# A change to a kernel

A Trainium2 kernel in raw Bass. Each change is traced through the code before it is run; then its result is given, and at the end why.

## The inputs

From the reference program:

~~~python
D_MODEL = 1024
BATCH = 1
SEQ = 128
DEPTH = 2
DEC_BATCH = 1
DEC_SEQ = 512
PAST_LEN = 128
GRID_W = 64
N_BRANCH = 3
BRANCH_W = D_MODEL // 2
HY_ORDER = 2
HY_WIDTH = BRANCH_W
HY_POS_BANDS = 16
HY_POS_DIM = 1 + 2 * HY_POS_BANDS
HY_FILT_HIDDEN = 64
HY_DECAY_TARGET = 1e-2
HY_FAST_DECAY = 0.3
HY_SLOW_DECAY = 1.5
NA_HEADS = 8
NA_HEAD_DIM = BRANCH_W // NA_HEADS
NA_WIN_ROWS = 8
NA_WIN_COLS = 16
DA_HEADS = 8
DA_HEAD_DIM = BRANCH_W // (2 * DA_HEADS)
DA_V_DIM = 2 * DA_HEAD_DIM
D_FF = -(-(8 * D_MODEL) // (3 * 256)) * 256
IN_W = 3 * HY_WIDTH + 3 * BRANCH_W + 3 * BRANCH_W + N_BRANCH * D_MODEL
ROPE_BASE = 10000.0
EPS = 1e-6
Q_BLOCK = 128
NEG_INF = -1e30
kernel_name = 'hybrid_diffusion_trunk_step'
~~~

The reference program's inputs, by name, type and shape:

~~~text
x_prompt: float32 [1, 128, 1024]
x_sample: float32 [1, 512, 1024]
cache_na_k: float32 [1, 2, 128, 8, 64]
cache_na_v: float32 [1, 2, 128, 8, 64]
cache_da_k: float32 [1, 2, 128, 8, 64]
cache_da_v: float32 [1, 2, 128, 8, 64]
c: float32 [1, 1024]
c_ctx: float32 [1024]
w_ada: float32 [2, 1024, 6144]
b_ada: float32 [2, 6144]
norm_mix: float32 [2, 1024]
norm_ffn: float32 [2, 1024]
w_in: float32 [2, 1024, 7680]
hy_conv_w: float32 [2, 3, 1536]
hy_conv_b: float32 [2, 1536]
hy_filt_w1: float32 [2, 33, 64]
hy_filt_b1: float32 [2, 64]
hy_filt_w2: float32 [2, 64, 64]
hy_filt_b2: float32 [2, 64]
hy_filt_w3: float32 [2, 64, 2048]
hy_filt_freq: float32 [2, 64]
hy_bias: float32 [2, 2, 512]
na_rpb: float32 [2, 8, 15, 31]
da_lambda: float32 [2, 4, 32]
da_subln: float32 [2, 64]
w_lift: float32 [2, 3, 512, 1024]
w_out: float32 [2, 1024, 1024]
w_ffn_in: float32 [2, 1024, 5632]
w_ffn_out: float32 [2, 2816, 1024]
norm_final: float32 [1024]
~~~

## The kernel

This version passes the check below. Parts that the changes do not touch are left out, as marked.

~~~python
import math
from contextlib import ExitStack
import numpy as np
import concourse.bass as bass
from concourse import mybir
F32 = mybir.dt.float32
F32R = mybir.dt.float32r
BF16 = mybir.dt.bfloat16
ALU = mybir.AluOpType
ACT = mybir.ActivationFunctionType
AX = mybir.AxisListType.X
DEPTH = 2
D = 1024
KD = D // 128
C = 128
L = 512
T = C + L
HALF = T // 2
# ... lines 19 to 21 left out
HEADS = 8
# ... lines 23 to 26 left out
KF = DFF // 128
KFH = KF // 2
# ... lines 29 to 32 left out
DA_SCALE = 32 ** -0.5
TW = T + 2
LAT0 = C + 1
N_UHY, N_NA, N_DA, N_MERGE, N_OUT = 12, 12, 12, 36, 8
N_FIN, N_FOUT = 2 * KFH, KFH
S_UHY = 0
S_NA = S_UHY + N_UHY
S_DA = S_NA + N_NA
S_MERGE = S_DA + N_DA
S_LAST = S_MERGE + 24
S_OUT = S_MERGE + N_MERGE
S_FFN = S_OUT + N_OUT
STRIPS = S_FFN + 2 * (N_FIN + N_FOUT)
# ... lines 46 to 56 left out
P_BADA, P_NMIX, P_NFFN, P_CW, P_CB, P_HB, P_END = 0, 48, 56, 64, 100, 112, 120
R_SUB, R_LAM, R_LI, R_END = 0, 64, 192, 194
W_LA, W_LB, W_CA, W_CB, W_EPS, W_M0, W_H0, W_END = 0, 1, 2, 3, 4, 5, 9, 11
def build(nc, a):
    ctx = ExitStack()
    with ctx:
# ... lines 63 to 65 left out
        def keep(name, shape, dt):
            size = int(np.prod(shape[1:])) * (2 if dt == BF16 else 4)
            t = nc.alloc_sbuf_tensor_at(name, list(shape), dt, offset=top[0])
            top[0] += -(-size // 32) * 32
            return t
# ... lines 71 to 73 left out
        whi = [keep(f"whi{i}", [128, KD, 128], F32R) for i in range(2)]
        wlo = [nc.alloc_sbuf_tensor_at(f"wlo{i}", [128, KD, 128], F32R, offset=off_raw + 4096 * i) for i in range(3)]
        ident = keep("ident", [128, 128], F32)
        identb = keep("identb", [128, 128], BF16)
        ones = keep("ones", [128, 128], F32)
# ... lines 79 to 81 left out
        wcol = keep("wcol", [128, W_END], F32)
        pars = keep("pars", [128, DEPTH, P_END], F32)
        reps = keep("reps", [128, DEPTH, R_END], F32)
        nfin = keep("nfin", [128, KD], F32)
        mod = keep("mod", [128, 48, 2], F32)
        amod = keep("amod", [128, 2, KD, 2], F32)
        mraw = keep("mraw", [128, 2 * N_ADA], F32)
        linvs = keep("linvs", [128, DEPTH, 16], F32)
        mx = keep("mx", [128, 4], F32)
        sums = keep("sums", [128, 2, 40], F32)
        rsum = keep("rsum", [128, 2, 40], F32)
        sum2, rsum2 = (t[:, :, :].rearrange("p a n -> p (a n)") for t in (sums, rsum))
# ... lines 94 to 99 stand in the diff
            off = base + int(round(kib * 1024))
            assert off % 4 == 0 and off + size <= nc.sbuf_usable_end, (name, off + size)
            return nc.alloc_sbuf_tensor_at(name, list(shape), dt, offset=off)
        hhi = at("hhi", 0, [128, KD, T], F32R)
        hlo = at("hlo", 20, [128, KD, T], F32R)
# ... lines 105 to 126 left out
        ada = [[at(f"ada{s}{i}", k + 4 * i, [128, D]) for i in range(ADA_SLOTS[s])]
               for s, k in enumerate((144.25, 140, 136.5))]
        cond = [at(f"cond{s}", k, [128, 2, D]) for s, k in enumerate((92, 81, 124.5))]
# ... lines 130 to 138 stand in the diff
        yhy_lo = at("yhy_lo", 40, [128, KB, T], F32R)
        zt = at("zt", 101.5, [128, NT, BW])
# ... lines 141 to 175 left out
        mghi = at("mghi", 111.5, [128, KD, T], F32R)
        mglo = at("mglo", 131.5, [128, KD, T], F32R)
        sig = [at(f"sig{i}", 91 + 2.5 * i, [128, T]) for i in range(2)]
        macc = at("macc", 96, [128, 2, T])
        ahi = at("ahi", 57.5, [128, KFH, T], F32R)
        alo = at("alo", 86, [128, KFH, T], F32R)
        silu = [at(f"silu{i}", 114.5 + 2.5 * i, [128, T]) for i in range(2)]
        gact = [at(f"gact{i}", 119.5 + 2.5 * i, [128, T]) for i in range(2)]
        xo = at("xo", 57.5, [128, KD, T])
        PS = ctx.enter_context(nc.psum_tensor("PS", [128, 8, 512], F32))
# ... lines 186 to 189 left out
        def pair(p):
            return PS[:, 2 * p:2 * p + 2, 0:HALF]
        def halves(ap):
            return ap.rearrange("p (h n) -> p h n", h=2)
# ... lines 194 to 199 left out
        s_xin = sem("x_in")
# ... lines 201 to 205 left out
        w_split = sem("strip_split")
        w_used = sem("strip_used")
# ... lines 208 to 210 left out
        s_out = sem("outputs_out")
# ... lines 212 to 220 left out
        s_spev = sem("spectrum_kept")
# ... lines 222 to 226 left out
        s_modr = sem("mod_ready")
        s_sq = sem("squares")
        s_ssa = sem("squares_added")
        s_ss = sem("square_sums")
        s_rt = sem("root")
        s_t = sem("normed")
        s_hi = sem("h_hi")
        s_h = sem("h_ready")
        s_u = sem("uhy_sum")
        s_uraw = sem("uhy_raw")
        s_uconv = sem("uhy_conv")
        s_zeo = sem("z_folded")
# ... lines 239 to 244 left out
        s_zb = sem("z_bias")
        s_zn = sem("z_next")
        s_yhi = sem("yhy_hi_done")
        s_yhy = sem("yhy_done")
        s_nq = sem("na_qk_sum")
        s_nqe = sem("na_qk_kept")
        s_nv = sem("na_v_sum")
# ... lines 252 to 263 left out
        s_dq = sem("da_qk_sum")
        s_dqe = sem("da_qk_raw")
        s_drope = sem("da_rope")
        s_dv = sem("da_v_sum")
        s_dve = sem("da_v_kept")
        s_dcache = sem("da_cache_in")
        s_lamv = sem("lambda_dots")
        s_lame = sem("lambda_exp")
# ... lines 272 to 279 left out
        s_dss = sem("da_square_sums")
        s_dsr = sem("da_root")
        s_don = sem("da_out_normed")
# ... lines 283 to 293 left out
        s_lused = sem("lift_used")
        s_gate = sem("gate_sum")
        s_sig = sem("gate_sigmoid")
        s_macc = sem("merged")
        s_mhi = sem("merged_hi")
        s_mg = sem("merged_done")
        s_o = sem("out_sum")
        s_x = sem("x_added")
        s_fi = sem("ffn_in_sum")
        s_silu = sem("ffn_silu")
        s_gact = sem("ffn_product")
        s_ahi = sem("ffn_hi")
        s_act = sem("ffn_act")
        s_f = sem("ffn_out_sum")
# ... lines 308 to 318 stand in the diff
        def steps_before(n):
            return min(5 * n, 40) + max(0, (312 * (min(n, 40) - 8)) // 32)
        def halves_in(steps):
            g, r = divmod(steps, 48)
            return 8 * g + (r // 8 if r < 32 else 4 + (r - 32) // 4)
        def nth(lay, s, n):
            return lay * per[s.num] + n
# ... lines 326 to 333 left out
        def _(sp):
# ... lines 335 to 342 left out
            for dst, src in ((pars[:, :, :], a["par"]), (reps[:, :, :], a["rep"]), (ident[:, :], a["ident"]),
                             (identb[:, :], a["identb"]), (maskb[:, :, :], a["maskb"]), (ropec[:, :], a["ropec"]),
                             (ropes[:, :], a["ropes"]), (nfin[:, :], a["nfin"])):
                sp.dma_start(dst, src).then_inc(s_const, 16)
            def ada_load(m):
                j = m % ADA_SLOTS[0]
                if m >= ADA_SLOTS[0]:
                    sp.wait_ge(ada_used[0], m - ADA_SLOTS[0] + 1)
                sp.dma_start(ada[0][j][:, :], a["w_ada"][0, m]).then_inc(ada_in[0][j], 16)
            def strip_load(n):
                if n >= 3:
                    sp.wait_ge(w_used, n - 1)
                sp.dma_start(wraw[n % 3][:, :, :].rearrange("p k n -> p (k n)"), a["w_strips"][n]).then_inc(w_in[n % 3], 16)
            for m in range(ADA_SLOTS[0]):
                ada_load(m)
            sp.dma_start(x[:, :, :], a["x_in"]).then_inc(s_xin, 16)
            for n in range(3):
                strip_load(n)
            for m in range(ADA_SLOTS[0], N_ADA1):
# ... lines 362 to 371 stand in the diff
                raw, hi, lo = (w[:, :, :].rearrange("p k n -> p (k n)") for w in (wraw[n % 3], whi[n % 2], wlo[n % 3]))
                if n in HI_ON_ACT:
# ... lines 374 to 380 stand in the diff
                nc.gpsimd.tensor_tensor(lo, raw, hi, ALU.subtract).then_inc(w_split, 1)
        @block.tensor
        def _(pe):
            def tiles_of(lay, idx, work, ready=None):
                n = lay * STRIPS + idx
# ... lines 386 to 393 stand in the diff
                            ins = pe.matmul(out[:, h, :], w[:, kt, :], mv[:, h * HALF:(h + 1) * HALF],
                                            start=start and m == 0, stop=stop and m == 2)
                            if t == m == h == 0:
# ... lines 397 to 402 stand in the diff
            def v_strips(lay, idx0, done):
                for s in range(4):
                    n = lay * STRIPS + idx0 + s
                    pe.wait_ge(w_split, n + 1)
                    for kk in range(2):
                        k = 2 * s + kk
                        wv = [w[:, 4 * kk:4 * kk + 4, :] for w in (whi[n % 2], wlo[n % 3])]
                        for i in range(NT):
                            for m, (hp, w) in enumerate(((hhi, wv[0]), (hhi, wv[1]), (hlo, wv[0]))):
                                ins = pe.matmul(PS[:, i, :], hp[:, k, i * 128:(i + 1) * 128], w,
                                                start=(k == 0 and m == 0), stop=(k == KD - 1 and m == 2))
# ... lines 414 to 425 stand in the diff
                    pe.wait_ge(s_fsin, lay + 1)
                for h in range(2):
                    ins = pe.matmul(PS[0:HID, 2 * lay + h, 0:HALF], w[:, :],
                                    src[0:w.shape[0], h * HALF:(h + 1) * HALF], start=True, stop=True)
# ... lines 430 to 453 left out
            def filter_spectra(lay, o, half):
                u = 2 * lay + o
                pe.wait_ge(s_heo, 2 * u + half + 1)
                for n in (range(N_A, 12) if half else range(N_A)):
# ... lines 458 to 463 left out
                    for r, i in enumerate(tiles):
                        if fc == 0:
                            w = {"A": cctab[:, :], "B": cstab[:, :], "alt": cstab[:, 0:1]}[kind]
                        else:
                            cols = slice((fc - 1) * 128, fc * 128) if kind != "alt" else slice(0, 1)
# ... lines 469 to 485 left out
            filter_spectra(0, 1, 1)
            filter_spectra(1, 0, 0)
# ... lines 488 to 505 stand in the diff
                        if i == 0:
                            if o == 0:
                                pe.wait_ge(s_uconv, nth(lay, s_uconv, 4))
                                pe.wait_ge(s_uraw, nth(lay, s_uraw, 12))
                            else:
                                pe.wait_ge(s_zn, nth(lay, s_zn, 4))
                        else:
                            pe.wait_ge(s_zeo, nth(lay, s_zeo, 4 * o + 4))
                        for c in range(KB):
                            src = uhy[:, c, 0:128] if i == 0 else \
# ... lines 516 to 720 left out
                for mp in range(4):
                    for m in range(2):
                        g = 2 * mp + m
                        if g >= 2:
                            pe.wait_ge(s_sig, nth(lay, s_sig, g - 1))
                        tiles_of(lay, S_LAST + 3 * mp + m, h_work(2 + m, s_gate))
                    if mp == 0:
                        pe.wait_ge(s_yda, nth(lay, s_yda, 5))
                    else:
                        pe.wait_ge(s_lused, nth(lay, s_lused, 2 * mp))
# ... lines 731 to 793 stand in the diff
                    act.wait_ge(ada_used[s], n - ADA_SLOTS[s] + 1)
                act.dma_start(ada[s][j][:, :], a["w_ada"][lm]).then_inc(ada_in[s][j], 16)
            for lay in range(DEPTH):
                for dst, src in ((fw1[lay][:, :], a["fw1"][lay]), (fw2[lay][:, :], a["fw2"][lay]),
                                 (fvec[lay][:, :], a["fvec"][lay])):
                    act.dma_start(dst, src).then_inc(s_fpar, 16)
# ... lines 800 to 810 left out
            def keep_spectrum(lay, o, n):
# ... lines 812 to 821 left out
                if kind == "alt":
                    act.drain()
                    st = hst[first % N_HST]
                    A(st[0:1, :], ps[0:1, :], ACT.Copy, scale=0.5 / (L if fc else C)).then_inc(s_spev, 1)
                    part = 2
                else:
# ... lines 828 to 833 left out
                    st = hst[first % N_HST]
# ... lines 835 to 838 left out
                    ins.then_inc(s_spev, 1)
                act.wait_ge(s_spev, g + 1)
                act.dma_start(spectra[lay, o, fc, :, part, :], st[:, :]).then_inc(s_spout[first % N_HST], 16)
            for lay in range(DEPTH):
                for o in range(2):
                    for n in range(12):
                        keep_spectrum(lay, o, n)
                        if lay == o == 1:
# ... lines 847 to 858 stand in the diff
            act.wait_ge(s_csd, 16)
# ... lines 860 to 879 stand in the diff
                        act.wait_ge(s_uconv, nth(lay, s_uconv, n - 1))
                    r = rawu[n % 2]
                    g = grid(r[:, LAT0 + 1:LAT0 + 1 + L])
                    p0, p1 = pair((n + 3) % 4)[:, 0, :], pair((n + 3) % 4)[:, 1, :]
                    A(r[:, 1:1 + C], p0[:, 0:C], ACT.Copy)
                    A(g[:, 0], rows_of(p0[:, C:C + 128]), ACT.Copy)
                    A(g[:, 1, 0:4], rows_of(p0[:, C + 128:HALF]), ACT.Copy)
                    A(g[:, 1, 4:8], rows_of(p1[:, 0:64]), ACT.Copy)
                    A(g[:, 2:4], p1[:, 64:HALF].rearrange("p (b r c) -> p b r c", b=2, c=BLK),
                      ACT.Copy).then_inc(s_uraw, 1)
                for o in range(2):
# ... lines 891 to 904 left out
                    for c in range(KB):
# ... lines 906 to 909 left out
                        A(ztmp[c % 2][:, 0:T + 1], uhy[:, c, 0:T + 1], ACT.Copy,
                          scale=pars[:, lay, P_HB + 4 * o + c:P_HB + 4 * o + c + 1]).then_inc(s_zb, 1)
# ... lines 912 to 998 left out
                def early_sigmoid(e):
# ... lines 1000 to 1002 left out
                    m, cols = r // 2, slice(r % 2 * HALF, (r % 2 + 1) * HALF)
# ... lines 1004 to 1013 left out
                for n in range(41):
# ... lines 1015 to 1020 left out
                    ready = halves_in(steps_before(n) + 2 * (steps_before(n + 1) - steps_before(n)) // 3)
# ... lines 1022 to 1025 left out
                A(ssq[:, :], ssq[:, :], ACT.Sqrt, bias=wcol[:, W_EPS:W_EPS + 1],
                  scale=1.0 / 64).then_inc(s_dsr, 1)
# ... lines 1028 to 1033 left out
                for qb in range(NT):
                    act.wait_ge(s_doT, nth(lay, s_doT, qb + 1))
                    A(yda_hi[:, :, qb * 128:(qb + 1) * 128], PS[:, qb % 2, :].rearrange("p (c n) -> p c n", c=KB),
                      ACT.Copy).then_inc(s_dyhi, 1)
                early_out(3)
                for i in range(4):
                    for m in range(2):
                        g = i * 2 + m
                        act.wait_ge(s_gate, nth(lay, s_gate, g + 1))
                        if g >= 2:
                            act.wait_ge(s_lused, nth(lay, s_lused, g - 1))
                        A(halves(sig[m][:, :]), pair(2 + m), ACT.Sigmoid).then_inc(s_sig, 1)
                    for m in range(2):
                        act.wait_ge(s_macc, nth(lay, s_macc, i * 2 + m + 1))
                        A(mghi[:, 2 * i + m, :], macc[:, m, :], ACT.Copy).then_inc(s_mhi, 1)
                    if i < 3:
# ... lines 1050 to 1063 stand in the diff
                        act.wait_ge(s_fi, nth(lay, s_fi, c + 1))
                        if c >= 2:
                            act.wait_ge(s_gact, nth(lay, s_gact, c - 1))
                        A(halves(silu[j % 2][:, :]), pair(2 * (j % 2)), ACT.Silu).then_inc(s_silu, 1)
                        act.wait_ge(s_gact, nth(lay, s_gact, c + 1))
                        A(ahi[:, j, :], gact[j % 2][:, :], ACT.Copy).then_inc(s_ahi, 1)
                        for k in range(2 * c + 8, 2 * c + 10) if f else range(c + 3, c + 4):
                            if c and k < len(late):
                                ada_load(2, LATE0[lay] + k, late[k])
                    if f == 0:
# ... lines 1074 to 1105 stand in the diff
                for c in range(2):
                    dve.drain()
                    ins = V.tensor_tensor_reduce(adap[s][:, :], ada[s][j][:, :], cond[s][:, c, :], 1.0, 0.0,
                                                 ALU.mult, ALU.add, mraw[:, 2 * m + c:2 * m + c + 1])
                ins.then_inc(ada_used[s], 1)
            def modulation(lay, m0, m1):
                dve.drain()
                V.tensor_tensor(mod[:, m0:m1, :], mraw[:, 2 * m0:2 * m1].rearrange("p (m s) -> p m s", s=2),
# ... lines 1114 to 1116 left out
            def norm_scale(lay, w):
                g = pars[:, lay, P_NMIX + 8 * w:P_NMIX + 8 * w + 8].unsqueeze(2).broadcast_to([128, KD, 2])
                V.scalar_tensor_tensor(amod[:, w], mod[:, 24 * w + 8:24 * w + 16, :], 1.0, g,
                                       ALU.add, ALU.mult).then_inc(s_modr, 1)
# ... lines 1121 to 1200 left out
                ada_dot(0, m, m)
            dve.wait_ge(s_const, 16 * 8)
# ... lines 1203 to 1214 stand in the diff
                    V.tensor_tensor(zeo[:, c, 0, :], lo, hi, ALU.add)
                    V.tensor_tensor(zeo[:, c, 1, :], lo, hi, ALU.subtract).then_inc(s_zeo, 1)
                for n in range(12):
                    dve.wait_ge(s_uraw, nth(lay, s_uraw, n + 1))
                    r, u = rawu[n % 2], uhy[:, n, 0:T + 1]
                    V.tensor_scalar(u, r[:, 1:T + 2], par[:, P_CW + 12 + n:P_CW + 13 + n],
                                    par[:, P_CB + n:P_CB + n + 1], ALU.mult, ALU.add)
# ... lines 1222 to 1224 left out
                    V.scalar_tensor_tensor(u, r[:, 2:T + 3], par[:, P_CW + 24 + n:P_CW + 25 + n], u,
                                           ALU.mult, ALU.add).then_inc(s_uconv, 1)
                    if n < 4:
                        fold(n)
                for o in range(2):
# ... lines 1230 to 1241 left out
                    for c in range(KB):
# ... lines 1243 to 1247 left out
                        lo, hi = t[:, LAT0:LAT0 + 256], t[:, LAT0 + 511:LAT0 + 255:-1]
# ... lines 1249 to 1389 left out
                for n in range(41):
# ... lines 1391 to 1396 left out
                    ready = halves_in(steps_before(n) + 2 * (steps_before(n + 1) - steps_before(n)) // 3)
# ... lines 1398 to 1418 left out
                for qb in range(NT):
                    dve.wait_ge(s_dyhi, nth(lay, s_dyhi, qb + 1))
                    cols = slice(qb * 128, (qb + 1) * 128)
                    V.tensor_tensor(yda_lo[:, :, cols], PS[:, qb % 2, :].rearrange("p (c n) -> p c n", c=KB),
                                    yda_hi[:, :, cols], ALU.subtract).then_inc(s_yda, 1)
                for i in range(4):
                    for m in range(2):
                        g = i * 2 + m
                        dve.wait_ge(s_lift, nth(lay, s_lift, g + 1))
                        dve.wait_ge(s_sig, nth(lay, s_sig, g + 1))
                        dve.wait_ge(s_back, nth(lay, s_back, 16 * (i + 1)))
                        V.tensor_tensor(halves(sig[m][:, :]), halves(sig[m][:, :]), pair(m), ALU.mult)
                        dve.drain()
                        V.tensor_tensor(macc[:, m, :], macc[:, m, :], sig[m][:, :], ALU.add).then_inc(s_lused, 1)
                        dve.drain().then_inc(s_macc, 1)
                    for m in range(2):
# ... lines 1435 to 1454 stand in the diff
                    if done == 0:
                        dve.wait_ge(s_cond[1], 16 * (lay + 1))
                    ada_dot(2, LATE0[lay] + done, m)
                    if done == KD - 1:
                        modulation(lay, N_ADA2, N_ADA)
                    if done == len(late) - 1 > KD:
# ... lines 1461 to 1463 left out
                for f in range(2):
                    for j in range(KFH):
# ... lines 1466 to 1468 left out
                        V.tensor_tensor(halves(gact[j % 2][:, :]), halves(silu[j % 2][:, :]), pair(2 * (j % 2) + 1),
                                        ALU.mult).then_inc(s_gact, 1)
                        dve.wait_ge(s_ahi, nth(lay, s_ahi, c + 1))
                        V.tensor_tensor(alo[:, j, :], gact[j % 2][:, :], ahi[:, j, :],
                                        ALU.subtract).then_inc(s_act, 1)
                        for _ in range(1 + f):
# ... lines 1475 to 1481 stand in the diff
                            for _ in range(2):
                                if done < len(late):
                                    late_dot()
# ... lines 1485 to 1502 stand in the diff
    for bits in (10, 10):
        scale = 2.0 ** (bits - math.ceil(math.log2(rest)))
        part = math.floor(rest * scale) / scale
        parts.append(part)
# ... lines 1507 to 1590 left out
    def cols(w, c0, k=KD):
# ... lines 1592 to 1661 left out
~~~

## The check

Each version is built for the chip and then run in the instruction-level simulator with its race detector on. The run must end, and the outputs must be finite and agree with the reference within bounds. A version can fail by a data race, a semaphore race, a deadlock, NaN or inf, wrong values, a read of memory that it has not written, or a refusal by the build. The simulator fills memory that was never written with NaN and refuses most reads of bytes that still belong to an earlier tile. The race detector takes semaphore waits and drains, with what follows from them, as order. Queue order serves between TensorE's matmuls and transposes, except in the row-tile case below; on another engine it does not order a compute instruction's write after an earlier compute instruction's read, whatever the distance. It also counts as data races, when nothing orders them, two engines on one PSUM bank and 32-partition quadrant, reads included; two matmuls from different row tiles of one tiling mode into one bank and quadrant; and two Pool instructions in which different Q7 cores both read or both write the same 16 partitions, the cores being counted from each operand's start partition. A wait on an engine's compute instruction covers its earlier compute instructions. Most reads of SBUF or PSUM bytes last written under another tensor's name are refused, padding included.

## Change 1, to the kernel above

~~~diff
--- before.py
+++ after.py
@@ -94,6 +94,7 @@
         coef = keep("coef", [128, 4], F32)
         lamt = keep("lamt", [128, 72], F32)
         ssq = keep("ssq", [128, 40], F32)
+        early = keep("early", [128, 1], F32)
         base = top[0]
         def at(name, kib, shape, dt=F32):
             size = int(np.prod(shape[1:])) * (2 if dt == BF16 else 4)
@@ -130,9 +131,8 @@
         adap = [at(f"adap{s}", k, [128, D]) for s, k in enumerate((130.5, 97, 132.5))]
         csig = at("csig", 40, [128, 2, D])
         sq = [at(f"sq{i}", 40 + 2.5 * i, [128, T]) for i in range(2)]
-        hf = [at(f"hf{i}", 40 + 2.5 * i, [128, T]) for i in range(2)]
         rstd = at("rstd", 45, [128, T])
-        tn = [at(f"tn{i}", 47.5 + 2.5 * i, [128, T]) for i in range(2)]
+        tn = [at(f"tn{i}", 47.5 + 2.5 * i, [128, T]) for i in range(3)]
         ssum = at("ssum", 47.5, [128, T])
         uhy = at("uhy", 40, [128, 12, TW])
         zeo = at("zeo", 92, [128, KB, 2, L // 2])
@@ -308,11 +308,11 @@
         s_xf = sem("x_ffn_added")
         s_xo = sem("y_normed")
         per = {s.num: n for n, sems in (
-            (1, (s_nv, s_dv, s_lamv, s_lame, s_dss, s_dsr, s_don)), (2, (s_modr, s_ss, s_rt)),
+            (1, (s_nv, s_dv, s_lamv, s_lame, s_dss, s_dsr, s_don)), (2, (s_modr,)), (4, (s_ss, s_rt)), (9, (s_o, s_x)), (17, (s_f, s_xf)), (18, (s_sq, s_ssa)),
             (4, (s_yhi, s_yhy)), (5, (s_nve, s_no, s_noT, s_nyhi, s_yna, s_dve, s_doT, s_dyhi, s_yda)),
-            (8, (s_zeo, s_zb, s_zn, s_nq, s_nqe, s_dq, s_dqe, s_drope, s_macc, s_mhi, s_mg, s_o, s_x)),
+            (8, (s_zeo, s_zb, s_zn, s_nq, s_nqe, s_dq, s_dqe, s_drope, s_macc, s_mhi, s_mg)),
             (10, (s_ztm, s_zt, s_z, s_y, s_inv)), (12, (s_u, s_uraw, s_uconv)),
-            (16, (s_sq, s_ssa, s_t, s_hi, s_h, s_f, s_xf)),
+            (32, (s_t, s_hi, s_h)),
             (22, (s_fi, s_silu, s_gact, s_ahi, s_act)), (32, (s_hgate, s_hsig, s_hlift, s_hlused)), (8, (s_lift, s_lused, s_gate, s_sig)), (32, (s_dcache,)),
             (40, (s_ns, s_nm, s_np, s_nt, s_npt, s_npv, s_ds, s_dm, s_dp, s_da, s_dt, s_dpt, s_dpv, s_do)),
             (48, (s_ncache,)), (64, (s_ko,)), (80, s_hld), (112, (s_tab,)), (64, (s_spill, s_back))) for s in sems}
@@ -362,10 +362,13 @@
                 ada_load(m)
             for n in range(3, DEPTH * STRIPS):
                 strip_load(n)
-            for k in range(KD):
-                sp.wait_ge(s_xo, k + 1)
-                sp.dma_start(a["y"][:, k, :], xo[:, k, :]).then_inc(s_out, 16)
-            sp.wait_ge(s_out, 16 * KD)
+            for k in (0, 4):
+                sp.wait_ge(s_xo, k + 4)
+                sp.dma_start(a["y"][:, k:k + 4, 0:HALF], xo[:, k:k + 4, 0:HALF]).then_inc(s_out, 16)
+            for k in range(0, KD, 2):
+                sp.wait_ge(s_xo, KD + k + 2)
+                sp.dma_start(a["y"][:, k:k + 2, HALF:T], xo[:, k:k + 2, HALF:T]).then_inc(s_out, 16)
+            sp.wait_ge(s_out, 16 * 6)
         @block.gpsimd
         def _(pool):
             for n in range(DEPTH * STRIPS):
@@ -374,7 +377,12 @@
                     pool.wait_ge(w_hi, n - HI_ON_ACT.start + 1)
                 else:
                     pool.wait_ge(w_in[n % 3], 16 * (n // 3 + 1))
-                    if n >= 2:
+                    lay, idx = divmod(n, STRIPS)
+                    if idx == S_FFN + 1:
+                        pool.wait_ge(s_o, nth(lay, s_o, 9))
+                    elif idx == S_UHY + 1 and lay:
+                        pool.wait_ge(s_f, nth(lay - 1, s_f, 17))
+                    elif n >= 2:
                         pool.wait_ge(w_used, n)
                     nc.gpsimd.tensor_scalar(hi, raw, 1.0, None, ALU.mult)
                     pool.drain()
@@ -386,8 +394,8 @@
                 wh, wl = whi[n % 2], wlo[n % 3]
                 pe.wait_ge(w_split, n + 1)
                 for t, (kt, hi, lo, p, start, stop, done) in enumerate(work):
-                    if ready is not None:
-                        pe.wait_ge(s_h, ready + kt + 1)
+                    if ready is not None and ready(t) is not None:
+                        pe.wait_ge(*ready(t))
                     out = pair(p)
                     for m, (w, mv) in enumerate(((wh, hi), (wh, lo), (wl, hi))):
                         for h in range(2):
@@ -397,6 +405,39 @@
                                 ins.then_inc(w_used, 1)
                     if done is not None:
                         ins.then_inc(done, 1)
+            def half_tile(n, kt, hi, lo, p, h, start, stop, used=False, done=None):
+                for m, (w, mv) in enumerate(((whi[n % 2], hi), (whi[n % 2], lo), (wlo[n % 3], hi))):
+                    ins = pe.matmul(pair(p)[:, h, :], w[:, kt, :], mv[:, h * HALF:(h + 1) * HALF],
+                                    start=start and m == 0, stop=stop and m == 2)
+                    if used and m == 0:
+                        ins.then_inc(w_used, 1)
+                if done is not None:
+                    ins.then_inc(done, 1)
+            def last_tile(work, nrm, done, waits):
+                for h in range(2):
+                    for k, (n, kt, hi, lo) in enumerate(work):
+                        if (h, k) in waits:
+                            pe.wait_ge(*waits[h, k])
+                        half_tile(n, kt, hi, lo, 3, h, k == 0, k == len(work) - 1,
+                                  used=h == 1 and k and n != work[k - 1][0],
+                                  done=done if k == len(work) - 1 else None)
+                        if h and k == len(work) // 2:
+                            norm_sums(nrm, 0)
+            def first_strips(lay, idx, pairs, done, nrm, between):
+                n = lay * STRIPS + idx
+                order = [(0, u, i - 2 * u) for i in range(KD + 2) for u in range(2) if 0 <= i - 2 * u < KD]
+                order += [(1, u, k) for u in range(2) for k in range(KD)]
+                for h, u, k in order:
+                    if k == 0 and h == 0:
+                        pe.wait_ge(w_split, n + u + 1)
+                        if u == 1 and between is not None:
+                            pe.wait_ge(*between)
+                    if u == 0:
+                        pe.wait_ge(s_h, 16 * nrm + 8 * h + k + 1)
+                    half_tile(n + u, k, hhi[:, k, :], hlo[:, k, :], pairs[u], h, k == 0, k == KD - 1,
+                              used=k == 0 and h == u, done=done[u] if h and k == KD - 1 else None)
+                    if nrm and (h, u, k) == (0, 0, 0):
+                        norm_sums(nrm, 1)
             def h_work(p, done):
                 return [(k, hhi[:, k, :], hlo[:, k, :], p, k == 0, k == KD - 1,
                          done if k == KD - 1 else None) for k in range(KD)]
@@ -414,12 +455,10 @@
                                 if kk == i == m == 0:
                                     ins.then_inc(w_used, 1)
                 ins.then_inc(done, 1)
-            def norm_sums(nrm):
-                pe.wait_ge(s_ssa, 8 * nrm + 8)
-                for h in range(2):
-                    ins = pe.matmul(pair(2)[:, h, :], ones[:, :], ssum[:, h * HALF:(h + 1) * HALF],
-                                    start=True, stop=True)
-                ins.then_inc(s_ss, 1)
+            def norm_sums(nrm, h):
+                pe.wait_ge(s_ssa, 9 * nrm + 8 + h)
+                pe.matmul(pair(2)[:, h, :], ones[:, :], ssum[:, h * HALF:(h + 1) * HALF],
+                          start=True, stop=True).then_inc(s_ss, 1)
             def mlp(lay, n):
                 w, src = (fw1[lay], feats) if n == 0 else (fw2[lay], farg[lay])
                 if n:
@@ -488,18 +527,16 @@
             filter_norm(1)
             filter_spectra(1, 0, 1)
             filter_spectra(1, 1, 0)
-            norm_sums(0)
+            norm_sums(0, 0)
+            norm_sums(0, 1)
             filter_spectra(1, 1, 1)
             pe.wait_ge(s_const, 16 * 8)
             for lay in range(DEPTH):
-                if lay:
-                    norm_sums(2 * lay)
-                for n in range(N_UHY):
+                first_strips(lay, S_UHY, (3, 0), (s_u, s_u), 2 * lay, (s_spev, 24 * DEPTH) if lay == 0 else None)
+                for n in range(2, N_UHY):
                     if n >= 4:
                         pe.wait_ge(s_uraw, nth(lay, s_uraw, n - 3))
-                    elif n == 1 and lay == 0:
-                        pe.wait_ge(s_spev, 24 * DEPTH)
-                    tiles_of(lay, S_UHY + n, h_work((n + 3) % 4, s_u), nth(lay, s_h, 0) if n == 0 else None)
+                    tiles_of(lay, S_UHY + n, h_work((n + 3) % 4, s_u))
                 pe.wait_ge(s_tab, nth(lay, s_tab, 16 * 7))
                 for o in range(2):
                     for i in range(NT):
@@ -731,63 +768,83 @@
                     tiles_of(lay, S_LAST + 3 * mp + 2, [
                         (4 * m + k, yda_hi[:, k, :], yda_lo[:, k, :], m, k == 0, k == KB - 1,
                          s_lift if k == KB - 1 else None) for m in range(2) for k in range(KB)])
-                pe.wait_ge(s_mg, nth(lay, s_mg, 8))
-                pe.wait_ge(s_sig, nth(lay, s_sig, 8))
-                for m in range(KD):
+                pe.wait_ge(s_lused, nth(lay, s_lused, 7))
+                for m in range(KD - 1):
+                    if m == 2:
+                        pe.wait_ge(s_sig, nth(lay, s_sig, 8))
                     if m >= 4:
                         pe.wait_ge(s_x, nth(lay, s_x, m - 3))
                     tiles_of(lay, S_OUT + m, [
                         (k, mghi[:, k, :], mglo[:, k, :], m % 4, k == 0, k == KD - 1,
-                         s_o if k == KD - 1 else None) for k in range(KD)])
-                norm_sums(2 * lay + 1)
+                         s_o if k == KD - 1 else None) for k in range(KD)],
+                        (lambda t: (s_mg, nth(lay, s_mg, t + 1))) if m == 0 else None)
+                n = lay * STRIPS + S_OUT + KD - 1
+                pe.wait_ge(w_split, n + 1)
+                pe.wait_ge(s_x, nth(lay, s_x, 4))
+                last_tile([(n, k, mghi[:, k, :], mglo[:, k, :]) for k in range(KD)], 2 * lay + 1, s_o, {})
                 for f in range(2):
                     s0 = S_FFN + f * (N_FIN + N_FOUT)
-                    if f:
-                        pe.wait_ge(s_xf, nth(lay, s_xf, 8))
-                    for j in range(KFH):
+                    if f == 0:
+                        first_strips(lay, s0, (0, 1), (None, s_fi), 2 * lay + 1, None)
+                    for j in range(1 - f, KFH):
                         c = f * KFH + j
                         if c >= 2:
                             pe.wait_ge(s_gact, nth(lay, s_gact, c - 1))
+                        if f and j < 2:
+                            pe.wait_ge(s_xf, nth(lay, s_xf, 6 + 2 * j))
                         for u in range(2):
-                            tiles_of(lay, s0 + 2 * j + u, h_work(2 * (j % 2) + u, s_fi if u else None),
-                                     nth(lay, s_h, 8) if c == u == 0 else None)
-                    pe.wait_ge(s_act, nth(lay, s_act, (f + 1) * KFH))
+                            tiles_of(lay, s0 + 2 * j + u, h_work(2 * (j % 2) + u, s_fi if u else None))
                     s1 = s0 + N_FIN
+                    pe.wait_ge(s_gact, nth(lay, s_gact, (f + 1) * KFH))
+                    mine = [(st, kt) + divmod(st * KD + kt, KFH) for st in range(N_FOUT) for kt in range(KD)]
                     for st in range(N_FOUT):
                         work = []
-                        for kt in range(KD):
-                            m, k = divmod(st * KD + kt, KFH)
-                            work.append((kt, ahi[:, k, :], alo[:, k, :], m % 4, k == 0, k == KFH - 1,
-                                         s_f if k == KFH - 1 else None))
+                        for _, kt, m, k in mine[st * KD:st * KD + KD]:
+                            if f == 0 or m < KD - 1:
+                                work.append((kt, ahi[:, k, :], alo[:, k, :], m % 4, k == 0, k == KFH - 1,
+                                             s_f if k == KFH - 1 else None))
                         for m in range(4, KD):
                             if (m * KFH) // KD == st:
                                 pe.wait_ge(s_xf, nth(lay, s_xf, f * 8 + m - 3))
-                        tiles_of(lay, s1 + st, work)
-            norm_sums(2 * DEPTH)
+                        if work:
+                            tiles_of(lay, s1 + st, work, lambda t: (s_act, nth(
+                                lay, s_act, f * KFH + st * KD + t + 1)) if st * KD + t < KFH else None)
+                    if f:
+                        work = [(lay * STRIPS + s1 + st, kt, ahi[:, k, :], alo[:, k, :])
+                                for st, kt, m, k in mine if m == KD - 1]
+                        new = [k for k in range(1, KFH) if work[k][0] != work[k - 1][0]][0]
+                        last_tile(work, 2 * lay + 2, s_f, {(0, new): (w_split, work[new][0] + 1)})
+            norm_sums(2 * DEPTH, 1)
         @block.scalar
         def _(act):
             A = nc.scalar.activation
-            def norm_squares(nrm, ks, xwait):
-                for k in ks:
-                    act.wait_ge(xwait[0], xwait[1] + (0 if xwait[0] is s_xin else k))
-                    if k >= 2:
-                        act.wait_ge(s_ssa, 8 * nrm + k - 1)
-                    A(sq[k % 2][:, :], x[:, k, :], ACT.Square).then_inc(s_sq, 1)
-            def norm_root(nrm):
-                act.wait_ge(s_ss, nrm + 1)
-                A(halves(rstd[:, :]), pair(2), ACT.Sqrt, bias=wcol[:, W_EPS:W_EPS + 1],
+            def norm_square(nrm, i, ready):
+                k, cols = (i, slice(0, T)) if i < KD - 1 else (KD - 1, slice((i - 7) * HALF, (i - 6) * HALF))
+                act.wait_ge(*ready)
+                if i >= 2:
+                    act.wait_ge(s_ssa, 9 * nrm + min(i - 1, 6))
+                A(sq[k % 2][:, cols], x[:, k, cols], ACT.Square).then_inc(s_sq, 1)
+            def norm_root(nrm, h):
+                act.wait_ge(s_ss, 2 * nrm + h + 1)
+                A(rstd[:, h * HALF:(h + 1) * HALF], pair(2)[:, h, :], ACT.Sqrt, bias=wcol[:, W_EPS:W_EPS + 1],
                   scale=1.0 / D).then_inc(s_rt, 1)
-            def norm_apply(nrm, ks):
-                which, shift = nrm % 2, 24 * (nrm % 2)
-                for k in ks:
-                    act.wait_ge(s_t, 8 * nrm + k + 1)
-                    if k >= 2:
-                        act.wait_ge(s_h, 8 * nrm + k - 1)
-                    for sgm, cols in enumerate((slice(0, C), slice(C, T))):
-                        A(hf[k % 2][:, cols], tn[k % 2][:, cols], ACT.Identity,
-                          bias=mod[:, shift + k, sgm:sgm + 1], scale=amod[:, which, k, sgm:sgm + 1])
-                    act.drain()
-                    A(hhi[:, k, :], hf[k % 2][:, :], ACT.Copy).then_inc(s_hi, 1)
+            def norm_high(nrm, i):
+                k, shift = i % KD, 24 * (nrm % 2)
+                act.wait_ge(s_t, 16 * nrm + i + 1)
+                for sgm, cols in SEGMENTS[i // KD]:
+                    ins = A(hhi[:, k, cols], tn[k % 3][:, cols], ACT.Identity, bias=mod[:, shift + k, sgm:sgm + 1])
+                ins.then_inc(s_hi, 1)
+            def norm_high_all(nrm, x_sem, x0):
+                A(early[:, :], wcol[:, W_EPS:W_EPS + 1], ACT.Sqrt)
+                for i in range(KD):
+                    norm_square(nrm, i, (x_sem, x0 + i + 1))
+                norm_root(nrm, 0)
+                norm_square(nrm, KD, (x_sem, x0 + KD + 1))
+                act.wait_ge(s_modr, nrm + 1)
+                for i in range(16):
+                    norm_high(nrm, i)
+                    if i == 2:
+                        norm_root(nrm, 1)
             def ada_load(s, n, lm):
                 j = n % ADA_SLOTS[s]
                 if n >= ADA_SLOTS[s]:
@@ -847,12 +904,15 @@
                             if n < 4:
                                 if n == 0:
                                     act.wait_ge(s_l1, DEPTH)
-                                norm_squares(0, (2 * n, 2 * n + 1), (s_xin, 16))
+                                for i in range(2 * n, 2 * n + 2 + n // 3):
+                                    norm_square(0, i, (s_xin, 16))
                             if n == N_A:
-                                norm_root(0)
+                                norm_root(0, 0)
+                                norm_root(0, 1)
                                 act.wait_ge(s_modr, 1)
                             if n > N_A:
-                                norm_apply(0, (2 * (n - N_A) - 2, 2 * (n - N_A) - 1))
+                                for i in range(4 * (n - N_A) - 4, 4 * (n - N_A)):
+                                    norm_high(0, i)
             for i in range(N_HST):
                 act.wait_ge(s_spout[i], 16 * 12 * 2 * DEPTH // N_HST)
             act.wait_ge(s_sp, 24 * DEPTH)
@@ -860,20 +920,16 @@
             act.wait_ge(s_const, 16 * 8)
             for lay in range(DEPTH):
                 if lay:
-                    norm_squares(2 * lay, range(KD), (s_xf, nth(lay - 1, s_xf, 9)))
+                    norm_high_all(2 * lay, s_xf, nth(lay - 1, s_xf, 8))
                     act.wait_ge(ada_used[2], LATE0[1])
                 for dst, src in ((fcos[:, :, :], a["fcos"]), (fsin[:, :, :], a["fsin"]),
                                  (icos[:, :, :], a["icos"]), (isin[:, :, :], a["isin"]), (cctab[:, :], a["cctab"]),
                                  (cstab[:, :], a["cstab"]), (csinv[:, :], a["csinv"])):
                     act.dma_start(dst, src).then_inc(s_tab, 16)
-                if lay:
-                    norm_root(2 * lay)
-                    act.wait_ge(s_modr, nth(lay, s_modr, 1))
-                    norm_apply(2 * lay, range(KD))
                 for b in range(2):
                     for col in (0, LAT0, LAT0 + 1 + L):
                         nc.scalar.activation(rawu[b][:, col:col + 1], ones[:, 0:1], ACT.Copy, scale=0.0)
-                act.wait_ge(s_h, nth(lay, s_h, 8))
+                act.wait_ge(s_h, nth(lay, s_h, 16))
                 for n in range(12):
                     act.wait_ge(s_u, nth(lay, s_u, n + 1))
                     if n >= 2:
@@ -1050,14 +1106,11 @@
                         act.wait_ge(s_mg, nth(lay, s_mg, 2 * i + 2))
                         act.wait_ge(s_spill, nth(lay, s_spill, 16 * 4))
                         act.dma_start(macc[:, :, :], part[i + 1]).then_inc(s_back, 16)
-                norm_squares(2 * lay + 1, range(KD), (s_x, nth(lay, s_x, 1)))
+                norm_high_all(2 * lay + 1, s_x, nth(lay, s_x, 0))
                 late = LATE[lay]
                 act.dma_start(cond[2][:, :, :], conds).then_inc(s_cond[1], 16)
                 for k in range(ADA_SLOTS[2]):
                     ada_load(2, LATE0[lay] + k, late[k])
-                norm_root(2 * lay + 1)
-                act.wait_ge(s_modr, nth(lay, s_modr, 2))
-                norm_apply(2 * lay + 1, range(KD))
                 for f in range(2):
                     for j in range(KFH):
                         c = f * KFH + j
@@ -1074,32 +1127,51 @@
                         for k in range(KFH + 3, KFH + 3 + 2 * KD):
                             if k < len(late):
                                 ada_load(2, LATE0[lay] + k, late[k])
-            norm_squares(2 * DEPTH, range(KD), (s_xf, nth(DEPTH - 1, s_xf, 9)))
-            norm_root(2 * DEPTH)
+            A(early[:, :], wcol[:, W_EPS:W_EPS + 1], ACT.Sqrt)
+            for i in range(KD):
+                norm_square(2 * DEPTH, i, (s_xf, nth(DEPTH - 1, s_xf, 9 + i)))
+            norm_root(2 * DEPTH, 0)
+            norm_square(2 * DEPTH, KD, (s_xf, nth(DEPTH - 1, s_xf, 17)))
+            norm_root(2 * DEPTH, 1)
         @block.vector
         def _(dve):
             V = nc.vector
-            def add_squares(nrm, k):
-                dve.wait_ge(s_sq, 8 * nrm + k + 1)
+            def add_squares(nrm, i):
+                k, cols = (i, slice(0, T)) if i < KD - 1 else (KD - 1, slice((i - 7) * HALF, (i - 6) * HALF))
+                dve.wait_ge(s_sq, 9 * nrm + i + 1)
                 dve.drain()
                 if k == 1:
                     V.tensor_tensor(ssum[:, :], sq[0][:, :], sq[1][:, :], ALU.add).then_inc(s_ssa, 2)
                 else:
-                    V.tensor_tensor(ssum[:, :], ssum[:, :], sq[k % 2][:, :], ALU.add).then_inc(s_ssa, 1)
-            def norm_apply(nrm):
-                dve.wait_ge(s_rt, nrm + 1)
-                V.reciprocal(rstd[:, :], rstd[:, :])
+                    V.tensor_tensor(ssum[:, cols], ssum[:, cols], sq[k % 2][:, cols], ALU.add).then_inc(s_ssa, 1)
+            def norm_recip(nrm, h):
+                dve.wait_ge(s_rt, 2 * nrm + h + 1)
+                cols = slice(h * HALF, (h + 1) * HALF)
+                V.reciprocal(rstd[:, cols], rstd[:, cols])
                 dve.drain()
-                def low(k):
-                    dve.wait_ge(s_hi, 8 * nrm + k + 1)
-                    V.tensor_tensor(hlo[:, k, :], hf[k % 2][:, :], hhi[:, k, :], ALU.subtract).then_inc(s_h, 1)
-                for k in range(KD):
-                    if k >= 2:
-                        dve.wait_ge(s_hi, 8 * nrm + k - 1)
-                    V.tensor_tensor(tn[k % 2][:, :], x[:, k, :], rstd[:, :], ALU.mult).then_inc(s_t, 1)
-                    if k >= 1:
-                        low(k - 1)
-                low(KD - 1)
+            def norm_scaled(nrm, i):
+                k = i % KD
+                if k >= 3:
+                    dve.wait_ge(s_h, 16 * nrm + i - 2)
+                for sgm, cols in SEGMENTS[i // KD]:
+                    ins = V.scalar_tensor_tensor(tn[k % 3][:, cols], x[:, k, cols], amod[:, nrm % 2, k, sgm:sgm + 1],
+                                                 rstd[:, cols], ALU.mult, ALU.mult)
+                ins.then_inc(s_t, 1)
+            def norm_low(nrm, i):
+                k, shift = i % KD, 24 * (nrm % 2)
+                dve.wait_ge(s_hi, 16 * nrm + i + 1)
+                for sgm, cols in SEGMENTS[i // KD]:
+                    ins = V.scalar_tensor_tensor(hlo[:, k, cols], tn[k % 3][:, cols], mod[:, shift + k, sgm:sgm + 1],
+                                                 hhi[:, k, cols], ALU.add, ALU.subtract)
+                ins.then_inc(s_h, 1)
+            def norm_apply(nrm, h, after_two=None):
+                for i in range(8 * h, 8 * h + 8):
+                    norm_scaled(nrm, i)
+                    if i == 8 * h + 1 and after_two is not None:
+                        add_squares(nrm, after_two)
+                    if i > 8 * h:
+                        norm_low(nrm, i - 1)
+                norm_low(nrm, 8 * h + 7)
             def ada_dot(s, n, m):
                 j = n % ADA_SLOTS[s]
                 dve.wait_ge(ada_in[s][j], 16 * (n // ADA_SLOTS[s] + 1))
@@ -1203,12 +1275,16 @@
             modulation(0, 0, N_ADA1)
             norm_scale(0, 0)
             even_odd(1, 1, 1)
-            for k in range(1, KD):
+            for k in range(1, KD + 1):
                 add_squares(0, k)
             filter_linv(1)
             for lay in range(DEPTH):
                 par, linv, rep = pars[:, lay], linvs[:, lay], reps[:, lay]
-                norm_apply(2 * lay)
+                if lay == 0:
+                    for h in range(2):
+                        norm_recip(0, h)
+                    for h in range(2):
+                        norm_apply(0, h)
                 def fold(c):
                     dve.drain()
                     lo, hi = uhy[:, c, LAT0:LAT0 + 256], uhy[:, c, LAT0 + 511:LAT0 + 255:-1]
@@ -1435,20 +1511,30 @@
                         dve.wait_ge(s_mhi, nth(lay, s_mhi, i * 2 + m + 1))
                         V.tensor_tensor(mglo[:, 2 * i + m, :], macc[:, m, :], mghi[:, 2 * i + m, :],
                                         ALU.subtract).then_inc(s_mg, 1)
-                def add_to_x(m, p, gate, done):
-                    p0, p1 = PS[:, 2 * p, :], PS[:, 2 * p + 1, :]
-                    for src, cols, sgm in ((p0[:, 0:C], slice(0, C), 0), (p0[:, C:HALF], slice(C, HALF), 1),
-                                           (p1[:, 0:HALF], slice(HALF, T), 1)):
-                        ins = V.scalar_tensor_tensor(x[:, m, cols], src, mod[:, gate + m, sgm:sgm + 1],
-                                                     x[:, m, cols], ALU.mult, ALU.add)
+                def add_to_x(m, p, gate, done, hs=(0, 1)):
+                    for h in hs:
+                        for sgm, cols in SEGMENTS[h]:
+                            ins = V.scalar_tensor_tensor(
+                                x[:, m, cols], PS[:, 2 * p + h, cols.start - h * HALF:cols.stop - h * HALF],
+                                mod[:, gate + m, sgm:sgm + 1], x[:, m, cols], ALU.mult, ALU.add)
                     ins.then_inc(done, 1)
-                for m in range(KD):
+                def last_add(nrm, gate, summed, n, done):
+                    add_squares(nrm, KD - 2)
+                    dve.wait_ge(summed, n)
+                    add_to_x(KD - 1, 3, gate, done, (0,))
+                    add_squares(nrm, KD - 1)
+                    norm_recip(nrm, 0)
+                    dve.wait_ge(summed, n + 1)
+                    add_to_x(KD - 1, 3, gate, done, (1,))
+                for m in range(KD - 1):
                     dve.wait_ge(s_o, nth(lay, s_o, m + 1))
                     add_to_x(m, m % 4, 16, s_x)
                     if m >= 2:
                         add_squares(2 * lay + 1, m - 1)
-                add_squares(2 * lay + 1, KD - 1)
-                norm_apply(2 * lay + 1)
+                last_add(2 * lay + 1, 16, s_o, nth(lay, s_o, 8), s_x)
+                norm_apply(2 * lay + 1, 0, KD)
+                norm_recip(2 * lay + 1, 1)
+                norm_apply(2 * lay + 1, 1)
                 late, done = LATE[lay], 0
                 def late_dot():
                     lm, m = late[done]
@@ -1475,7 +1561,7 @@
                             if done < len(late):
                                 late_dot()
                                 done += 1
-                    for m in range(KD):
+                    for m in range(KD - f):
                         dve.wait_ge(s_f, nth(lay, s_f, f * 8 + m + 1))
                         add_to_x(m, m % 4, 40, s_xf)
                         if f == 0:
@@ -1485,18 +1571,25 @@
                                     done += 1
                         elif m >= 2:
                             add_squares(2 * lay + 2, m - 1)
-                add_squares(2 * lay + 2, KD - 1)
-            dve.wait_ge(s_rt, 2 * DEPTH + 1)
-            V.reciprocal(rstd[:, :], rstd[:, :])
-            dve.drain()
-            for k in range(KD):
-                V.scalar_tensor_tensor(xo[:, k, :], x[:, k, :], nfin[:, k:k + 1], rstd[:, :],
-                                       ALU.mult, ALU.mult).then_inc(s_xo, 1)
+                last_add(2 * lay + 2, 40, s_f, nth(lay, s_f, 16), s_xf)
+                if lay < DEPTH - 1:
+                    norm_apply(2 * lay + 2, 0, KD)
+                    norm_recip(2 * lay + 2, 1)
+                    norm_apply(2 * lay + 2, 1)
+            add_squares(2 * DEPTH, KD)
+            for h in range(2):
+                if h:
+                    norm_recip(2 * DEPTH, h)
+                cols = slice(h * HALF, (h + 1) * HALF)
+                for k in range(KD):
+                    V.scalar_tensor_tensor(xo[:, k, cols], x[:, k, cols], nfin[:, k:k + 1], rstd[:, cols],
+                                           ALU.mult, ALU.mult).then_inc(s_xo, 1)
 SPECTRA = (("A", 0), ("alt", 0), ("A", 1), ("alt", 1), ("A", 2), ("A", 3), ("A", 4),
            ("B", 0), ("B", 1), ("B", 2), ("B", 3), ("B", 4))
 N_A = 7
 N_HST = 6
 Z_BANK, CTX_BANK = (6, 4), 5
+SEGMENTS = (((0, slice(0, C)), (1, slice(C, HALF))), ((1, slice(HALF, T)),))
 MAGIC = 1.5 * 2.0 ** 23
 def _two_pi_parts():
     rest, parts = 2 * math.pi, []
~~~

### Trace

1. Hunks in order.
 - Buffers: `early` [128,1] is added; `hf` is removed; `tn` becomes three slots at 47.5, 50 and 52.5.
 - `per`: `s_ss, s_rt` 4; `s_o, s_x` 9; `s_f, s_xf` 17; `s_sq, s_ssa` 18; `s_t, s_hi, s_h` 32.
 - SP: `y` leaves in six DMAs.
 - Pool: the waits before strips `S_FFN + 1` and, in layer 1, `S_UHY + 1`.
 - PE: `tiles_of` takes `ready(t)`; new `half_tile`, `last_tile`, `first_strips`; `norm_sums` by halves (banks 4, 5); call sites for UHY, out projection and FFN; `w_used` increments move.
 - ACT: `norm_square`, `norm_root` by half, `norm_high`, `norm_high_all`.
 - DVE: `add_squares` in eight steps, `norm_recip`, `norm_scaled`, `norm_low`, `last_add`, `xo` by halves; `SEGMENTS`.

2. Buffers. `early` takes 32 bytes; the growth is small and the whole layout is not printed. `tn[0]` shares 47.5 with `ssum`. Does the half-0 write of `tn[0]` destroy sums still needed? It touches columns 0:320. `norm_recip(nrm, 0)` waits on `s_rt`, which follows `s_ss` of the half-0 `norm_sums`, so those columns have been read. Columns 320:640 are written only by `norm_apply(.., 1)`, after `norm_recip(nrm, 1)`. Closed. `tn[2]` covers 52.5 to 55, and `ahi` and `xo` begin at 57.5. Other tenants in the filter phase are left out.

3. Counts of the norm semaphores. `add_squares(1)` adds 2, i=2..8 add one each: 9 per norm, two norms per layer, 18. `s_ss` and `s_rt`: 2 per norm. `s_t`, `s_hi`, `s_h`: 16 per norm. `s_o`: 7 from `range(KD - 1)` plus 2 from `last_tile`, 9. `s_f`: 8 + 7 + 2 = 17. All agree with `per`.

4. Slot reuse. `norm_square` i=4 writes `sq[0]`, last read by `add_squares(2)`, at which point `s_ssa` is 3; the wait is `min(3, 6)` = 3. i=7 writes `sq[1]`, read by `add_squares(5)`, value 6, wait 6. i=8 uses the other columns and also waits 6. For `tn`, i=3 waits `s_h` 16*nrm+1, which is `norm_low(0)`; that had itself waited on `s_hi`, so both readers are done. i=8..10 use the other half's columns. Closed.

5. DVE reads after its own writes. The Trainium skill's VectorE page says the pipeline flush does not make a same-engine read after write safe. `norm_recip` ends with `dve.drain()`. `x[:, 7, 0:320]` is drained by `add_squares(nrm, KD - 1)`, and the other half by `add_squares(nrm, KD)`, before `norm_scaled` reads them. `norm_low` waits on ACT's `s_hi`, which follows `s_t`. Closed.

6. PSUM. `last_tile` writes bank 6, then bank 7; DVE reads bank 6 after the first `s_o` while PE writes bank 7. Banks 4 and 5 were last read by `add_to_x(6)`, which precedes the `s_ssa` that `norm_sums` waits on. Closed.

7. Order of half 1 of a norm. `first_strips` issues `norm_sums(nrm, 1)` after (0, 0, 0). It needs `add_squares(.., KD)`, placed after `norm_scaled` i=1. ACT makes that square before `norm_high`, needing only `s_x` 9, which `last_add` gives. No cycle there.

8. `w_used`. Its printed consumers are `sp.wait_ge(w_used, n - 1)` for loading strip n and, in Pool, `elif n >= 2: pool.wait_ge(w_used, n)`. So each strip must increment once: in that `elif` branch Pool can split strip n only if strips 0..n-1 have given n increments. Constants: S_OUT = 12+12+12+36 = 72, S_FFN = 80; `DFF` 2816 gives KFH = 11, STRIPS = 80 + 2*33 = 146.
 - `first_strips` for UHY: strip 0 increments at (0, 0, 0), strip 1 at (1, 1, 0). Two strips, two increments.
 - `tiles_of` increments at `t == m == h == 0`, and `v_strips` at `kk == i == m == 0`: one a strip.

9. FFN end, f=1. `mine` position 77 is the first with m=7, in strip 9 of the eleven; strip 10 (positions 80..87) is all m=7. Strip 9 still has m=6 work, so `tiles_of` increments for it. Strip 10's `work` is empty there; in `last_tile` the list is three entries of strip 9, then eight of strip 10. `used=h == 1 and k and n != work[k - 1][0]` is true at h=1, k=3. So both strips increment once.

10. Out projection. `for m in range(KD - 1)` runs strips 72..78 through `tiles_of`: one increment each. Strip 79 is `n = lay * STRIPS + S_OUT + KD - 1` and goes only to `last_tile([(n, k, ...) for k in range(KD)], ...)`. Does that increment? At h=0, `h == 1` is false. At h=1, k=0, `k` is 0. At h=1, k=1..7, n equals `work[k - 1][0]`, because all eight entries hold the same n. `used` is never true, and `half_tile` increments `w_used` only under `if used and m == 0`. Strip 79 gives nothing; previously `tiles_of` gave its increment.

11. Consequence in layer 0. After strip 79 `w_used` stands at 79, from strips 0..78. Pool at n=80 has idx 80, not `S_FFN + 1` = 81, so it waits `w_used` >= 80. PE's `first_strips(lay, s0, ...)` begins with `pe.wait_ge(w_split, n + u + 1)`, at least 81, which needs Pool to finish strip 80. The next possible increment is strip 80's own, behind that wait. SP's load of strip 81 also waits for 80. A cycle.

12. Could left-out lines escape it? `HI_ON_ACT` is not printed, and a strip in it takes the other Pool branch. The printed ACT code between the merge loop and the FFN loop makes no strip split. Even if strip 80 escaped, `w_used` after strip 81 would be 81 at most, and strip 82 waits for 82 before the PE work that could raise it. Could unseen PE code give a surplus increment? Then in the passing version `w_used` >= n would hold one strip early and let `whi[n % 2]` be overwritten under strip n-2's matmuls, so one per strip is the count that the waits presuppose.

13. Remaining places. The six `y` DMAs wait for 4, 8, then 10, 12, 14, 16 of `s_xo`, matching half-by-half order; `s_out` 96 matches. Pool's replacement waits are sound: `s_o` 9 means strip 79 is finished before `whi[1]` is rewritten for strip 81, and `s_f` 17 covers strip 145 for strip 147.

14. Weighing. The only fault found is the missing `w_used` increment of strip 79. It is independent of the schedule: Pool, PE and SP stop at the start of layer 0's FFN. The unprinted tenants of `tn[2]` leave a small chance of an earlier race. The forecast is a hang.

Verdict before the run: it deadlocks (chance of passing: 4 in 100).

### Result

The version deadlocked.

~~~text
DeadlockException: Deadlock detected!
simulate(): machine quiescent with 30 timeline(s) still parked — deadlock:
  core 0 I-1228: parked on SemWait { wait: SyncWait { sync_type: semaphore, id: 116, ant_name: Some("strip_used"), wait_mode: sem_ge_imm, wait_value: Some(80), wait_reg: None }, receive_overhead_ns: 35 }
  core 0 I-21215: parked on SemWait { wait: SyncWait { sync_type: semaphore, id: 155, ant_name: Some("square_sums"), wait_mode: sem_ge_imm, wait_value: Some(4), wait_reg: None }, receive_overhead_ns: 8 }
[cut]
~~~

## Trying a fix

Steps 10 and 11 found this. The first line's `strip_used` wait for 80 is the one that strip 79 leaves short at 79; the second line's `square_sums` wait for 4 is ACT's `norm_root(1, 1)`, starved because `norm_sums(1, 1)` sits behind strip 80.

~~~diff
--- before.py
+++ after.py
@@ -420,5 +420,6 @@
                             pe.wait_ge(*waits[h, k])
                         half_tile(n, kt, hi, lo, 3, h, k == 0, k == len(work) - 1,
-                                  used=h == 1 and k and n != work[k - 1][0],
+                                  used=(h == 1 and k and n != work[k - 1][0]) or
+                                  (h == k == 0 and work[0][0] == work[-1][0]),
                                   done=done if k == len(work) - 1 else None)
                         if h and k == len(work) // 2:
~~~

Strip 79 now increments at its first matmul, after strip 78's last, so `w_used` reaches 80 and frees only slots that strip 79 does not use. Strip 81 still waits for `s_o` 9. The FFN list spans two strips, so its count stays unchanged. The sum is 146 a layer. The remaining risk is a race the hang hid, likely around the unprinted tenants of `tn[2]`; the printed waits look complete. Chance of passing: 85 in 100.

The patched version passed the check.

The run confirms that one increment at strip 79's first matmul removes the hang, and that the simulator finds no race behind it, around `tn[2]` included; the patched version was not run on a chip. The patch cures the fault and gives up no overlap and no other part of the change. The printed code shows no other strip without its increment. The sum of 146 a layer takes it that the left-out PE lines still give one increment a strip, as they did before the change.

## Why change 1 failed

The deciding rule comes from the code's own waits: each strip must raise `w_used` once, at a point where the strip before it is finished. Before the change `tiles_of` did this at the first matmul of each out-projection strip. The condition in `last_tile` fits a list that crosses from one strip to the next, as the FFN tail's does, and not a list of one strip. No other printed line makes up the lack, so a chip would hang too (not run); the Trainium skill's page on debugging hangs lists unsatisfiable semaphore waits as a cause.

The trace in hindsight. The forecast of a hang was right. Step 10 decided it, with step 11 giving the cycle.

Step 7 is false where it says of the i = 8 square "needing only `s_x` 9": `norm_square` also waits for `s_ssa` at 9*nrm + 6, and `norm_root(nrm, 0)` before it on ACT waits for `s_ss` at 2*nrm + 1. Those waits are met before the stall, so the finding stands.

Step 12 rested on the left-out `HI_ON_ACT` and unseen PE code. The parked wait settles that no surplus increment made up the lack. Step 2 left the other tenants of `tn[2]` open; the patched version shows no race there in the simulator.

To carry over. When a shared per-strip increment moves from a general loop into a special tail with a condition, evaluate that condition for every call site, including a call whose work comes from a single strip, and compare the count with the waits on the other engines.
